# A change to a kernel

A Trainium2 kernel in raw Bass. Each change is traced through the code before it is run; then its result is given, and at the end why.

## The inputs

From the reference program:

~~~python
D_MODEL = 1024
BATCH = 1
SEQ = 1024
DEPTH = 1
DEC_BATCH = 8
DEC_SEQ = 8
PAST_LEN = 2048
PAGE_SIZE = 128
HEAD_DIM = 64
MLA_HEADS = 8
MLA_Q_RANK = 256
MLA_KV_RANK = 128
MLA_NOPE = 64
MLA_ROPE = 32
MLA_V = 64
DIL_HEADS = 8
DIL_PAIRS = ((128, 1), (512, 4), (2048, 16))
MAX_WINDOW = 2048
D_MIX = MLA_HEADS * MLA_V + DIL_HEADS * HEAD_DIM
IN_COLS = MLA_Q_RANK + MLA_KV_RANK + MLA_ROPE + 3 * DIL_HEADS * HEAD_DIM
D_FF = 2816
CONV_W = 3
ROPE_THETA = 10000.0
EPS = 1e-6
Q_BLOCK = 128
NEG = -1e30
MLA_SCALE = (MLA_NOPE + MLA_ROPE) ** -0.5
DIL_SCALE = HEAD_DIM ** -0.5
kernel_name = "hymba_mla_dilated_swa_convffn_step"
_drawn_inputs = setup_inputs
def setup_inputs(seed: int = 0) -> dict:
    key = jax.random.key(seed)
    ks = jax.random.split(key, 32)
    f32 = jnp.float32
    def nrm(k, shape, scale):
        return jax.random.normal(k, shape, f32) * scale
    def gain(k, shape):
        return 1.0 + 0.05 * jax.random.normal(k, shape, f32)
    n_pages = PAST_LEN // PAGE_SIZE
    n_pool = (DEC_BATCH * n_pages * 5) // 4
    w_buf = min(MAX_WINDOW, PAST_LEN)
    page_table = jax.random.permutation(ks[0], n_pool)[:DEC_BATCH * n_pages].reshape(DEC_BATCH, n_pages).astype(jnp.int32)
    return {
        "x_prompt": nrm(ks[1], (BATCH, SEQ, D_MODEL), 1.0),
        "x_sample": nrm(ks[2], (DEC_BATCH, DEC_SEQ, D_MODEL), 1.0),
        "cache_kv_latent": nrm(ks[3], (DEPTH, n_pool, PAGE_SIZE, MLA_KV_RANK), 1.0),
        "cache_k_rope": nrm(ks[4], (DEPTH, n_pool, PAGE_SIZE, MLA_ROPE), 1.0),
        "state_win_k": nrm(ks[5], (DEPTH, DEC_BATCH, w_buf, DIL_HEADS, HEAD_DIM), 1.0),
        "state_win_v": nrm(ks[6], (DEPTH, DEC_BATCH, w_buf, DIL_HEADS, HEAD_DIM), 1.0),
        "state_ffn_conv": nrm(ks[7], (DEPTH, DEC_BATCH, CONV_W - 1, D_FF), 1.0),
        "page_table": page_table,
        "g_attn": gain(ks[8], (DEPTH, D_MODEL)),
        "w_in": nrm(ks[9], (DEPTH, D_MODEL, IN_COLS), D_MODEL ** -0.5),
        "g_q_a": gain(ks[10], (DEPTH, MLA_Q_RANK)),
        "w_q_b": nrm(ks[11], (DEPTH, MLA_Q_RANK, MLA_HEADS * (MLA_NOPE + MLA_ROPE)), MLA_Q_RANK ** -0.5),
        "g_kv_a": gain(ks[12], (DEPTH, MLA_KV_RANK)),
        "w_uk": nrm(ks[13], (DEPTH, MLA_KV_RANK, MLA_HEADS * MLA_NOPE), MLA_KV_RANK ** -0.5),
        "w_uv": nrm(ks[14], (DEPTH, MLA_KV_RANK, MLA_HEADS * MLA_V), MLA_KV_RANK ** -0.5),
        "w_out": nrm(ks[15], (DEPTH, D_MIX, D_MODEL), D_MIX ** -0.5),
        "g_ffn": gain(ks[16], (DEPTH, D_MODEL)),
        "w_gate": nrm(ks[17], (DEPTH, D_MODEL, D_FF), D_MODEL ** -0.5),
        "w_up": nrm(ks[18], (DEPTH, D_MODEL, D_FF), D_MODEL ** -0.5),
        "conv_w": nrm(ks[19], (DEPTH, CONV_W, D_FF), CONV_W ** -0.5),
        "conv_b": nrm(ks[20], (DEPTH, D_FF), 0.01),
        "w_down": nrm(ks[21], (DEPTH, D_FF, D_MODEL), D_FF ** -0.5),
        "g_final": gain(ks[22], (D_MODEL,)),
    }
def setup_inputs(seed=0):
    import zlib
    import numpy as np
    out = dict(_drawn_inputs(seed))
    spreads = {}
    factors = {'cache_k_rope': 3.695, 'g_q_a': 8.0, 'conv_b': 8.0}
    for name, (base, spread) in spreads.items():
        noise = np.random.default_rng([zlib.crc32(name.encode()), seed]).standard_normal(out[name].shape)
        drawn = base * np.exp(spread * noise) if base else spread * noise
        out[name] = __import__('jax').numpy.asarray(drawn.astype(out[name].dtype))
    for name, factor in factors.items():
        out[name] = (out[name] * factor).astype(out[name].dtype)
    return out
~~~

## The kernel

This version passes the check below. Parts that the changes do not touch are left out, as marked.

~~~python
import concourse.bass as bass
from concourse import mybir
from contextlib import ExitStack
import numpy as np
F32 = mybir.dt.float32
F32R = mybir.dt.float32r
I32 = mybir.dt.int32
ALU = mybir.AluOpType
ACT = mybir.ActivationFunctionType
AX = mybir.AxisListType
P = 128
D_MODEL = 1024
SEQ = 1024
DEC_B = 8
DEC_T = 8
PAST = 2048
# ... lines 17 to 26 left out
EPS = 1e-6
NEG = -1e30
HUGE = 3e38
# ... lines 30 to 33 left out
PT = SEQ // P
NT = PT + 1
NS = DEC_B * DEC_T
TOK = SEQ + NS
KC = D_MODEL // P
HW = HEADS * HD
PAGES = PAST // PAGE
PAIRS = HEADS // 2
# ... lines 42 to 44 left out
GROUPS = ((0, G0), (G0, HW), (G0 + HW, HW), (G0 + 2 * HW, HW))
# ... lines 46 to 94 left out
    last = False
    def __init__(self, n, half, odd):
        self.n, self.half, self.odd = n, half, odd
        self.first = isinstance(n, int) and n == 0
        self.second = isinstance(n, int) and n == 1
# ... lines 100 to 102 left out
    def of(n):
        step = Step(n, n // 2, n % 2)
        if n:
            step.back = Step.of(n - 1)
        return step
def staged(eng, prep, main, count=NT, lead=None):
    turns = (count - 2) // 2
    if lead is None:
        prep(Step.of(0))
        prep(Step.of(1))
    else:
        lead()
    main(Step.of(0))
    with eng.Fori(0, turns) as it:
        for u in range(2):
            here = Step(it * 2 + (1 + u), it + u, (1 + u) % 2)
            ahead = Step(it * 2 + (2 + u), it + 1, u)
            ahead.back = here
            prep(ahead)
            main(here)
    for n in range(2 * turns + 1, count):
        here, ahead = Step.of(n), Step.of(n + 1)
        here.last = n == count - 1
        if not here.last:
            ahead.last = n + 1 == count - 1
            prep(ahead)
        main(here)
def project(nc, sem, io):
    ctx = ExitStack()
    with ctx:
        sb = lambda n, s, d=F32: ctx.enter_context(nc.sbuf_tensor(n, s, d))
        ps = lambda n, s: ctx.enter_context(nc.psum_tensor(n, s, F32))
# ... lines 135 to 162 left out
        xms, xrs, cms, crs, half, eps = (st[:, a:b] for a, b in ((0, 1), (1, 2), (2, 4), (4, 6), (6, 8), (8, 10)))
        zp = [ps(f"zp{g}", [P, 512]) for g in range(4)]
        xp = [ps(f"xp{i}", [P, 4, P]) for i in range(2)]
        cp = ps("cp", [P, 1024])
        S = {n: sem(n) for n in (
            "p_const wload0 wload1 wload2 wload3 xload0 xload1 rload0 rload1 w_hi w_lo p_half x_ms x_eps x_rs xn_ok xT_ps xT_hi xT_lo "
            "z0_ps z1_ps z2_ps z3_ps c_ms c_eps c_rs cn_ok cT_ps cT_hi cT_lo kr_a kr_ok d_a dq_ok dk_ok dv_ok "
            "q_ps q_nope q_a q_ok kv_ps k_nope k_rope v_ok "
            "o_c o_kr o_dq o_dk o_dv o_q o_k o_v sink").split()}
        wi = io["w_in"].rearrange("(k p) n -> p k n", p=P)
        loads = []
        for g, (c0, n) in enumerate(GROUPS):
# ... lines 175 to 193 left out
        block = ctx.enter_context(nc.Block())
# ... lines 195 to 263 left out
        def _(pool):
            nc.gpsimd.memset(half, -0.5).then_inc(S["p_half"], 1)
            nc.gpsimd.memset(eps, EPS).then_inc(S["p_half"], 1)
            pool.wait_ge(S["p_half"], 2)
            def rows_root(t):
                pool.wait_ge(S["x_ms"], t.n + 1)
                nc.gpsimd.tensor_tensor(xms, xms, eps[:, 0:1], ALU.add).then_inc(S["x_eps"], 1)
                pool.wait_ge(S["x_eps"], t.n + 1)
                nc.gpsimd.tensor_tensor(xrs, xms, half[:, 0:1], ALU.pow).then_inc(S["x_rs"], 1)
            def main(t):
                pool.wait_ge(S["c_ms"], t.n + 1)
                nc.gpsimd.tensor_tensor(cms, cms, eps, ALU.add).then_inc(S["c_eps"], 1)
                pool.wait_ge(S["c_eps"], t.n + 1)
                nc.gpsimd.tensor_tensor(crs, cms, half, ALU.pow).then_inc(S["c_rs"], 1)
                if not ends(t):
                    rows_root(t.after_next())
            def lead():
                rows_root(Step.of(0))
                rows_root(Step.of(1))
            staged(pool, lambda t: None, main, lead=lead)
# ... lines 284 to 340 left out
            def lead():
                square(Step.of(0))
                weights(0, 4)
                prep(Step.of(0))
                weights(4, 8)
                square(Step.of(1))
                prep(Step.of(1))
                weights(8, len(loads))
# ... lines 349 to 413 left out
            def lead():
                normalize(Step.of(0))
                weights(0, 4)
                prep(Step.of(0))
                weights(4, 8)
                normalize(Step.of(1))
                prep(Step.of(1))
                weights(8, len(loads))
# ... lines 422 to 434 left out
            def product(out, terms, done):
                n = len(terms) * 3
                i = 0
                for lh, ll, rh, rl in terms:
                    for a, b in ((lh, rh), (lh, rl), (ll, rh)):
                        last = nc.tensor.matmul(out, a, b, start=(i == 0), stop=(i == n - 1))
                        i += 1
                if done:
                    last.then_inc(S[done], 1)
# ... lines 444 to 479 left out
        self.banks = [ps(f"{tag}_bank{i}", [P, 512]) for i in range(count)]
        self.S = {n: sem(f"{tag}_{n}") for n in ("bank_ps", "bank_hi", "bank_d", "bank_a")}
        self.use, self.by, self.free, self.high = {}, [], {}, {}
# ... lines 483 to 485 left out
        self.by = [e for e, _ in used["tensor"]]
        self.use = {e: u for u, e in enumerate(self.by)}
        self.high = {e: n + 1 for n, e in enumerate(e for e, kind in used["scalar"] if kind == "hd")}
# ... lines 489 to 508 left out
        self.nc, self.io, self.kind, self.ring = nc, io, kind, ring
# ... lines 510 to 530 left out
        self.S = {n: sem(t(n)) for n in (
            "table q_in0 q_in1 k_in0 k_in1 v_in k_lo k_ok v_hi v_lo neg_go exp recip norm o_ps o_a o_d o_out0 o_out1 sink").split()}
# ... lines 533 to 598 left out
        for e, _ in E:
# ... lines 600 to 606 left out
        S, io, nc = self.S, self.io, self.nc
# ... lines 608 to 637 left out
    def gpsimd(self, pool, e):
        S, nc = self.S, self.nc
        if e[0] == "over":
            k = e[1]
            s = k % PT
            w = (s + 1) * P
            pool.wait_ge(S["recip"], k + 1)
            for h in range(2):
                p = self.pr[:, k % 2, h, 0:w]
                nc.gpsimd.tensor_scalar(p, p, self.rden[:, k % 2, h:h + 1], 1.0, ALU.mult, ALU.mult)\
                    .then_inc(S["norm"], 1)
        elif e[0] == "split_v":
            n = e[1]
            pool.wait_ge(S["v_in"], 16 * n + 16)
            if n >= 2:
                pool.wait_ge(S["o_ps"], (n - 1) * PT)
            vh, vl = self.vh[n % 2], self.vl[n % 2]
            nc.gpsimd.tensor_scalar(vh[:], self.vn[:], 1.0, 1.0, ALU.mult, ALU.mult).then_inc(S["v_hi"], 1)
            pool.wait_ge(S["v_hi"], n + 1)
            nc.gpsimd.tensor_tensor(vl[:], self.vn[:], vh[:].bitcast(F32), ALU.subtract).then_inc(S["v_lo"], 1)
    def scalar(self, act, e):
        S, R, nc = self.S, self.ring.S, self.nc
# ... lines 660 to 703 left out
        S, R, nc = self.S, self.ring.S, self.nc
# ... lines 705 to 756 left out
        S, R, nc = self.S, self.ring.S, self.nc
# ... lines 758 to 813 left out
class LatentSide:
    def __init__(self, nc, sem, sb, ps, io, prompt):
        self.nc, self.io = nc, io
# ... lines 817 to 847 left out
        self.S = {n: sem("m_" + n) for n in (
            "pages const q_in w_in new_in c_new0 c_new1 c_new2 qn_ok q3_h q3_l w_h w_l rw3_h rw3_l pre_h "
            "r3_h r3_l c_hi cs neg_go turn_go exp recip stored").split()}
# ... lines 851 to 899 left out
    def half(self, b):
        return slice(b % 2 * NS, b % 2 * NS + NS)
    def sync(self, sp, e):
        S, io = self.S, self.io
# ... lines 904 to 942 left out
        S, nc = self.S, self.nc
# ... lines 944 to 977 left out
        S, R, nc = self.S, self.ring.S, self.nc
# ... lines 979 to 1045 left out
    def vector(self, dve, e):
        S, R, nc = self.S, self.ring.S, self.nc
# ... lines 1048 to 1073 left out
        elif k in ("s", "s_new"):
# ... lines 1075 to 1077 left out
            if k == "s":
                src, tab, cols = bank[rows, :], self.zero[rows, 0:512], slice(512 * h, 512 * h + 512)
            else:
                src, tab, cols = bank[rows, 0:DEC_T], self.fresh[rows, :], slice(PAST, PAST + DEC_T)
# ... lines 1082 to 1087 left out
            low, at = HUGE, 0
            if k == "s":
                self.ring.done(dve, ("s", e[1] - 1) if h else ("s_new", b))
                low, at = self.st[rows, h:h + 1], h + 1
# ... lines 1092 to 1114 left out
    def tensor(self, pe, e):
        S, R, nc = self.S, self.ring.S, self.nc
        k = e[0]
        def product(out, terms):
            for i, (a, b) in enumerate(terms):
                last = nc.tensor.matmul(out, a, b, start=(i == 0), stop=(i == len(terms) - 1))
            return last
# ... lines 1122 to 1189 left out
        elif k in ("p", "p_new"):
# ... lines 1191 to 1195 left out
            if k == "p":
                for j in range(8):
                    at = (8 * e[2] + j) * P
# ... lines 1199 to 1217 left out
        elif k == "final":
            self.ring.done(pe, ("fold", DEC_B - 1))
            pe.wait_ge(S["w_l"], 1)
            for h in range(HEADS):
                cols = slice(h // 2 * P, h // 2 * P + P)
# ... lines 1223 to 1256 left out
def latent_attention(nc, sem, io):
    with ExitStack() as ctx:
        sb = lambda n, s, d=F32: ctx.enter_context(nc.sbuf_tensor(n, s, d))
        ps = lambda n, s: ctx.enter_context(nc.psum_tensor(n, s, F32))
# ... lines 1261 to 1266 left out
        block = ctx.enter_context(nc.Block())
        @block.sync
        def _(sp):
            for i, e in turns["sync"]:
                sides[i].sync(sp, e)
            for side in sides:
                side.sync_end(sp)
        @block.gpsimd
        def _(pool):
            for i, e in turns["gpsimd"]:
                sides[i].gpsimd(pool, e)
        @block.scalar
        def _(act):
            for i, e in turns["scalar"]:
                sides[i].scalar(act, e)
        @block.vector
        def _(dve):
            for i, e in turns["vector"]:
                sides[i].vector(dve, e)
        @block.tensor
        def _(pe):
            for i, e in turns["tensor"]:
                sides[i].tensor(pe, e)
class WindowSide:
    def __init__(self, nc, sem, sb, ps, io, prompt):
        self.nc, self.io = nc, io
# ... lines 1293 to 1310 left out
        self.SC, self.O = (ps(f"w_{n}_ps", [P, 512]) for n in "so")
        self.S = {n: sem("w_" + n) for n in (
            "const q_in k_in0 k_in1 k_in2 k_new0 k_new1 k_new2 v_in0 v_in1 v_new0 v_new1 pads neg_go turn_go "
            "qb s_ps s_free exp recip v_hi v_ok o_ps o_ok stored").split()}
        self.plan()
    KEYS = ((96, 96, 96, 96), (96 + DEC_T, 96, 96, 96), (P, P, P, P))
    AT = (0, 384, 776)
# ... lines 1318 to 1349 left out
    def half(self, b):
# ... lines 1351 to 1362 left out
        S, io = self.S, self.io
# ... lines 1364 to 1385 left out
    def gpsimd(self, pool, e):
        S, nc = self.S, self.nc
        if e[0] == "setup":
            for a in (*self.qb_h, *self.qb_l):
                nc.gpsimd.memset(a[:].bitcast(F32), 0.0).then_inc(S["pads"], 1)
        elif e[0] == "v_split":
            m = e[1]
            b, u = divmod(m, 3)
            pool.wait_ge(S[f"v_in{m % 2}"], 16 * (m // 2) + 16)
            if u == 1:
                pool.wait_ge(S[f"v_new{m % 2}"], 16 * len([x for x in range(m + 1) if x % 3 == 1 and x % 2 == m % 2]))
            if m >= 2:
                pool.wait_ge(S["o_ps"], m - 1)
            v, hi, lo = self.v[m % 2], self.v_h[m % 2], self.v_l[m % 2]
            parts = ([(FAR_ROWS, 0, 4)], [(FAR_ROWS + DEC_T, 0, 1), (FAR_ROWS, 1, 4)], [(P, 0, 4)])[u]
            for n, t0, t1 in parts:
                nc.gpsimd.tensor_scalar(hi[0:n, t0:t1], v[0:n, t0:t1], 1.0, 1.0, ALU.mult, ALU.mult).then_inc(S["v_hi"], 1)
            pool.wait_ge(S["v_hi"], m + 1 + (m + 2) // 3)
            for n, t0, t1 in parts:
                last = nc.gpsimd.tensor_tensor(lo[0:n, t0:t1], v[0:n, t0:t1], hi[0:n, t0:t1].bitcast(F32), ALU.subtract)
            last.then_inc(S["v_ok"], 1)
    def scalar(self, act, e):
        S, R, nc = self.S, self.ring.S, self.nc
# ... lines 1409 to 1411 left out
        elif e[0] == "q_block":
# ... lines 1413 to 1418 left out
            for qb, qT in ((self.qb_h[b % 2], self.qT_h), (self.qb_l[b % 2], self.qT_l)):
                block = qb[:, b % 2 * NS:].rearrange("p (i n) -> p i n", i=PAIRS)
# ... lines 1421 to 1447 left out
    def vector(self, dve, e):
        S, R, nc = self.S, self.ring.S, self.nc
# ... lines 1450 to 1459 left out
        elif e[0] == "score":
# ... lines 1461 to 1466 left out
            cols = slice(self.AT[u], self.AT[u] + w)
# ... lines 1468 to 1501 left out
    def tensor(self, pe, e):
        S, R, nc = self.S, self.ring.S, self.nc
# ... lines 1504 to 1510 left out
        elif e[0] == "k_turn":
# ... lines 1512 to 1518 left out
            at = 0
# ... lines 1520 to 1539 left out
        elif e[0] == "p_turn":
# ... lines 1541 to 1544 left out
            for t in range((8, 4)[i]):
                u = 2 if i else t // 4
                at = self.AT[u] + sum(self.KEYS[u][:t % 4])
# ... lines 1548 to 1570 left out
def dilated_attention(nc, sem, io):
    with ExitStack() as ctx:
        sb = lambda n, s, d=F32: ctx.enter_context(nc.sbuf_tensor(n, s, d))
        ps = lambda n, s: ctx.enter_context(nc.psum_tensor(n, s, F32))
        ring = Ring(nc, sem, ps, "l", 5)
        prompt = PromptSide(nc, sem, sb, ps, io, 1, ring)
        sample = WindowSide(nc, sem, sb, ps, io, prompt)
# ... lines 1578 to 1580 left out
        block = ctx.enter_context(nc.Block())
        @block.sync
        def _(sp):
            for i, e in turns["sync"]:
                sides[i].sync(sp, e)
            for side in sides:
                side.sync_end(sp)
        @block.gpsimd
        def _(pool):
            for i, e in turns["gpsimd"]:
                sides[i].gpsimd(pool, e)
        @block.scalar
        def _(act):
            for i, e in turns["scalar"]:
                sides[i].scalar(act, e)
        @block.vector
        def _(dve):
            for i, e in turns["vector"]:
                sides[i].vector(dve, e)
        @block.tensor
# ... lines 1601 to 1649 stand in the diff
            def main(t):
                pool.wait_ge(S["ms"], t.n + 1)
# ... lines 1652 to 1667 stand in the diff
                    act.wait_ge(S["x_ps"], t.n * 2)
# ... lines 1669 to 1674 stand in the diff
                    act.wait_ge(S["x_ps"], t.n * 2 + (i + 1))
                    n = P if not t.last else NS
# ... lines 1677 to 1693 stand in the diff
                    dve.wait_ge(S["x_in"], 32)
                    dve.wait_ge(S["const"], 16)
                    dve.wait_ge(S["pad"], 1)
                dve.wait_ge(S["m_ps"], t.n + 1)
                h = acc[:, bass.ds(t.n, 1), :].rearrange("p a d -> p (a d)")
                nc.vector.tensor_tensor(h, mp[t.odd][:], h, ALU.add).then_inc(S["h_ok"], 1)
                dve.wait_ge(S["rs"], t.n + 1)
                nc.vector.scalar_tensor_tensor(out=hn, in0=h, scalar=rs, in1=g[:], op0=ALU.mult,
                                               op1=ALU.mult).then_inc(S["hn_ok"], 1)
                if not ends(t):
                    split(t.after_next())
                for i in range(2):
                    dve.wait_ge(S["x_hi"], t.n * 2 + (i + 1))
                    n = P if not t.last else NS
                    cols = bass.ds(t.n * P, n)
                    nc.vector.tensor_tensor(hT_l[:, 4 * i:4 * i + 4, cols], xp[i][:, :, 0:n],
                                            hT_h[:, 4 * i:4 * i + 4, cols].bitcast(F32),
# ... lines 1711 to 1738 stand in the diff
                        pe.wait_ge(S["x_lo"], t.n * 2 - (1 - i))
# ... lines 1740 to 1747 stand in the diff
    LASTS = (DEC_B + 1) * (CONV_W - 1)
# ... lines 1749 to 1785 stand in the diff
            with eng.Fori(1, ITER - 1) as i:
# ... lines 1787 to 1794 stand in the diff
                    sp.wait_ge(S[n + "_lo"], f)
                sp.dma_start(w_raw[n][:], wsrc[n][:, :, bass.ds(f * P, P)]).then_inc(S[n + "_in"], 16)
            def load_d(i, start=False):
                if not start:
# ... lines 1799 to 1805 stand in the diff
            sp.dma_start(rows[taps:taps + CONV_W, :], io["conv_w"]).then_inc(S["rows"], 16)
            sp.dma_start(rows[taps + CONV_W:COEF, :], io["conv_b"]).then_inc(S["rows"], 16)
            def body(i, start=False):
                load("g", i * 2 + 1)
                load("u", i * 2 + 1)
                load_d(i, start)
                load("g", i * 2 + 2)
                load("u", i * 2 + 2)
# ... lines 1814 to 1817 left out
            def tail(i):
                for t in range(NT):
                    sp.wait_ge(S["y_ok"], t + 1)
                    dst, n = (io["y_prompt"][t * P:(t + 1) * P, :], P) if t < PT else (io["y_sample"], NS)
                    sp.dma_start(dst, (gc, sg)[t % 2][0:n, 0:D_MODEL]).then_inc(S[f"out{t % 2}"], 16)
                sp.wait_ge(S["last_ev"], (FC + 3) // 4)
                sp.dma_start(io["p_ffn_conv"], rows[0:CONV_W - 1, :]).then_inc(S["out"], 16)
                sp.dma_start(io["s_ffn_conv"], rows[CONV_W - 1:LASTS, :]).then_inc(S["out"], 16)
                for n, k in (("out", 2), ("out0", (NT + 1) // 2), ("out1", NT // 2)):
# ... lines 1827 to 1843 stand in the diff
            def move(i):
                n = (PAST - DEC_T) // MOVES
                for src, dst in (("state_win_k", "s_win_k"), ("state_win_v", "s_win_v")):
                    pool.dma_start(io[dst][:, bass.ds(i * n, n), :], io[src][:, bass.ds(i * n + DEC_T, n), :])\
                        .then_inc(io["moved"], 16)
            def body(i):
                split("g", i * 2 + 1)
                split("u", i * 2 + 1)
                split_d(i)
                move(i)
# ... lines 1854 to 1861 stand in the diff
                split("u", i * 2 + 1)
                split_d(i)
            def tail(i):
                for t in range(NT):
                    pool.wait_ge(S["ms"], t + 1)
                    nc.gpsimd.tensor_tensor(ms[t], ms[t], eps, ALU.add).then_inc(S["eps"], 1)
# ... lines 1868 to 1875 stand in the diff
            def chunk(i, c, more, down):
                f = i * 2 + c
# ... lines 1878 to 1880 left out
                act.wait_ge(S["g_ps"], f + 1)
# ... lines 1882 to 1884 left out
                nc.scalar.activation(gc[:, 0:MAIN], gp[:, 0:MAIN], ACT.Identity, scale=w2, bias=b).then_inc(S["sink"], 1)
# ... lines 1886 to 1891 left out
                nc.scalar.copy(l[:, 0:CONV_W - 1], gsp[:, SAMPLE - CONV_W + 1:SAMPLE]).then_inc(S["sink"], 1)
# ... lines 1893 to 1898 left out
                if not start:
                    act.wait_ge(S["a_lo"], f)
                nc.scalar.activation(sg[:], gc[:], ACT.Silu).then_inc(S["silu"], 1)
                if more:
                    act.wait_ge(S["u_ps"], f + 1)
                    high("u", f + 1)
# ... lines 1905 to 1907 left out
                nc.scalar.copy(a_hi[:, c, 0:TOK], sg[:]).then_inc(S["a_hi"], 1)
                if c == 0:
# ... lines 1910 to 1917 stand in the diff
                chunk(0, 0, True, False)
# ... lines 1919 to 1925 left out
            def tail(i):
                for t in range(NT):
# ... lines 1928 to 1930 left out
                    nc.scalar.activation((gc, sg)[t % 2][:, 0:D_MODEL], acc[:, t, :], ACT.Square, scale=D_MODEL ** -0.5,
                                         accum_out=ms[t]).then_inc(S["ms"], 1)
                for q in range((FC + 3) // 4):
                    n = min(4, FC - 4 * q)
                    act.wait_ge(S["last_ps"], q + 1)
                    src = (gp, gp, up, up)[q % 4][:, (q % 2) * 512:(q % 2) * 512 + n * P]
# ... lines 1937 to 1944 stand in the diff
                        n = i * DT + (2 * t + h - DT + 1)
                        dve.wait_ge(S["d_ps"], n)
                        a = acc[:, t, h * 512:(h + 1) * 512]
                        nc.vector.tensor_tensor(a, dp[h][:], a, ALU.add).then_inc(S["d_add"], 1)
                    yield t
            def chunk(i, c, down):
# ... lines 1951 to 1975 left out
                nc.vector.tensor_tensor(sg[:, 0:MAIN], up[:, 0:MAIN], sg[:, 0:MAIN], ALU.mult).then_inc(S["mul"], 1)
                dve.wait_ge(S["a_hi"], f + 1)
                nc.vector.tensor_tensor(a_lo[:, c, 0:TOK], sg[:], a_hi[:, c, 0:TOK].bitcast(F32), ALU.subtract)\
                    .then_inc(S["a_lo"], 1)
# ... lines 1980 to 1984 left out
            def tail(i):
                def last(t):
                    dve.wait_ge(S["rs"], t + 1)
                    nc.vector.scalar_tensor_tensor(out=(gc, sg)[t % 2][:, 0:D_MODEL], in0=acc[:, t, :], scalar=rs[t],
# ... lines 1989 to 1991 left out
                        last(t - 1)
# ... lines 1993 to 2000 stand in the diff
                if not (isinstance(f, int) and f == 0):
                    pe.wait_ge(S[free], f)
                    if n == "g":
                        pe.wait_ge(S["copied"], f)
                for k in range(KC):
                    for i, (w, x) in enumerate(((w_hi, hT_h), (w_hi, hT_l), (w_lo, hT_h))):
                        s, e = k == 0 and i == 0, k == KC - 1 and i == 2
                        for c0, c1 in ((0, 512), (512, MAIN)):
# ... lines 2009 to 2014 stand in the diff
                for t in range(NT):
                    for h in range(2):
# ... lines 2017 to 2019 left out
                        for c in range(2):
                            for j, (a, w) in enumerate(((a_hi, d_hi), (a_hi, d_lo), (a_lo, d_hi))):
                                last = nc.tensor.matmul(dp[h][:], a[:, c, t * P:(t + 1) * P],
                                                        w[:, c, h * 512:(h + 1) * 512], start=(c == 0 and j == 0),
# ... lines 2024 to 2038 stand in the diff
            def body(i):
                product("g", i * 2)
                product("u", i * 2)
                down(i)
                product("g", i * 2 + 1)
                product("u", i * 2 + 1)
            def tail(i):
                down(i)
                for q in range((FC + 3) // 4):
# ... lines 2048 to 2050 left out
                    for j in range(n):
                        dst = (gp, gp, up, up)[q % 4][0:LASTS, (q % 2) * 512 + j * P:(q % 2) * 512 + (j + 1) * P]
                        last = nc.tensor.transpose(dst, lasts[:, 4 * q + j, :], ident[:])
                    last.then_inc(S["last_ps"], 1)
            first(0)
            body(1)
# ... lines 2057 to 2072 stand in the diff
                    used.append(own.enter_context(nc.semaphore(name)))
                    return used[-1]
                phase(nc, sem, io)
# ... lines 2076 to 2114 left out
    arrays, io = {}, {}
# ... lines 2116 to 2119 left out
        io[name] = ap.rearrange(_VIEWS[name]) if name in _VIEWS else ap
    for name, shape in _OUTS:
        ap = nc.dram_tensor(f"out_{name}", shape, F32, kind="ExternalOutput").ap()
        io[name] = ap.rearrange(_VIEWS[name])
    for name, shape in _SCRATCH.items():
        io[name] = nc.dram_tensor(f"scratch_{name}", shape, F32, kind="Internal").ap()
# ... lines 2126 to 2128 left out
~~~

## The check

Each version is built for the chip and then run in the instruction-level simulator with its race detector on. The run must end, and the outputs must be finite and agree with the reference within bounds. A version can fail by a data race, a semaphore race, a deadlock, NaN or inf, wrong values, a read of memory that it has not written, or a refusal by the build. The simulator fills memory that was never written with NaN and refuses most reads of bytes that still belong to an earlier tile.

## Change 1, to the kernel above

~~~diff
--- before.py
+++ after.py
@@ -1601,49 +1601,46 @@
         def _(pe):
             for i, e in turns["tensor"]:
                 sides[i].tensor(pe, e)
-def output_projection(nc, sem, io):
-    acc, hT_h, hT_l = io["acc"], io["hT_h"], io["hT_l"]
-    ctx = ExitStack()
-    with ctx:
+def output_projection(nc, sem, io, banks, ahead):
+    acc, hT_h, hT_l, wide, turn = io["acc"], io["hT_h"], io["hT_l"], banks["wide"], banks["turn"]
+    with ExitStack() as ctx:
         sb = lambda n, s, d=F32: ctx.enter_context(nc.sbuf_tensor(n, s, d))
-        ps = lambda n, s: ctx.enter_context(nc.psum_tensor(n, s, F32))
         wh = sb("o_wh", [P, KC, D_MODEL], F32R)
         wl = sb("o_wl", [P, KC, D_MODEL], F32R)
         work = sb("o_work", [P, 2, D_MODEL])
         stage = work[:, 0, :].rearrange("p (k t) -> p k t", k=KC)
         hn = work[:, 1, :]
+        second = hn.rearrange("p (k t) -> p k t", k=KC)
         oT_h = [sb(f"o_th{i}", [P, KC, P], F32R) for i in range(2)]
         oT_l = [sb(f"o_tl{i}", [P, KC, P], F32R) for i in range(2)]
         g = sb("o_g", [P, D_MODEL])
         ident = io["ident_sb"]
         st = sb("o_st", [P, 4])
         ms, rs, half, eps = (st[:, i:i + 1] for i in range(4))
-        mp = [ps(f"o_m{i}", [P, D_MODEL]) for i in range(2)]
-        xp = [ps(f"o_x{i}", [P, 4, P]) for i in range(2)]
+        mp = wide
+        xp = [t[:].rearrange("p (k n) -> p k n", k=4) for t in turn]
         S = {n: sem("o_" + n) for n in (
             "const x_in w_in0 w_in1 w_in2 w_in3 w_in4 w_in5 w_in6 w_in7 t_in w_hi w_lo t_hi t_lo m_ps h_ok ms eps rs hn_ok x_ps x_hi x_lo c_half pad").split()}
         ends = lambda t: isinstance(t.n, int) and t.n > NT - 3
-        block = ctx.enter_context(nc.Block())
-        @block.sync
-        def _(sp):
+        def sync(sp):
             w = io["w_out"].rearrange("(k p) n -> p k n", p=P)
             def load(t, cols, n):
-                if not t.first:
+                if not t.first and not t.second:
                     sp.wait_ge(S["t_lo"], t.n)
-                sp.dma_start(stage[:, :, 0:n], io["s_o"].rearrange("k p t -> p k t")[:, :, cols]).then_inc(S["t_in"], 16)
+                sp.dma_start((second if t.second else stage)[:, :, 0:n], io["s_o"].rearrange("k p t -> p k t")[:, :, cols]).then_inc(S["t_in"], 16)
             load(Step.of(0), slice(0, P), P)
+            load(Step.of(1), slice(P, 2 * P), P)
             for k in range(KC):
                 sp.dma_start(acc[:, k, :], w[:, k, :]).then_inc(S[f"w_in{k}"], 16)
             sp.dma_start(g[:], io["g_ffn"].partition_broadcast(P)).then_inc(S["const"], 16)
+            ahead["sync"](sp)
             sp.dma_start(acc[0:NS, PT, :], io["x_sample"]).then_inc(S["x_in"], 16)
-            load(Step.of(1), slice(P, 2 * P), P)
             sp.wait_ge(S["w_lo"], KC)
             sp.dma_start(acc[:, 0:PT, :], io["x_prompt"].rearrange("(t p) d -> p t d", p=P)).then_inc(S["x_in"], 16)
             with sp.Fori(2, PT) as n:
                 load(Step(n, None, None), bass.ds(n * P, P), P)
             load(Step.of(PT), slice(SEQ, TOK), NS)
-        @block.gpsimd
-        def _(pool):
+        def gpsimd(pool):
             nc.gpsimd.memset(half, -0.5).then_inc(S["c_half"], 1)
             nc.gpsimd.memset(eps, EPS).then_inc(S["c_half"], 1)
             pool.wait_ge(S["c_half"], 2)
@@ -1652,16 +1649,16 @@
                 nc.gpsimd.tensor_tensor(ms, ms, eps, ALU.add).then_inc(S["eps"], 1)
                 pool.wait_ge(S["eps"], t.n + 1)
                 nc.gpsimd.tensor_tensor(rs, ms, half, ALU.pow).then_inc(S["rs"], 1)
+            ahead["gpsimd"](pool)
             main(Step.of(0))
             with pool.Fori(1, NT) as n:
                 main(Step(n, None, None))
-        @block.scalar
-        def _(act):
+        def scalar(act):
             def split(t):
                 act.wait_ge(S["t_in"], t.n * 16 + 16)
                 if not t.first and not t.second:
                     act.wait_ge(S["m_ps"], t.n - 1)
-                nc.scalar.copy(oT_h[t.odd][:], stage).then_inc(S["t_hi"], 1)
+                nc.scalar.copy(oT_h[t.odd][:], second if t.second else stage).then_inc(S["t_hi"], 1)
             def main(t):
                 act.wait_ge(S["h_ok"], t.n + 1)
                 if not t.first:
@@ -1669,6 +1666,8 @@
                     act.wait_ge(S["rs"], t.n)
                 nc.scalar.activation(hn, acc[:, bass.ds(t.n, 1), :].rearrange("p a d -> p (a d)"), ACT.Square,
                                      scale=D_MODEL ** -0.5, accum_out=ms).then_inc(S["ms"], 1)
+                if t.last:
+                    ahead["scalar_last"](act)
                 if not ends(t):
                     split(t.after_next())
                 for i in range(2):
@@ -1677,17 +1676,16 @@
                     nc.scalar.copy(hT_h[:, 4 * i:4 * i + 4, bass.ds(t.n * P, n)], xp[i][:, :, 0:n]).then_inc(S["x_hi"], 1)
             def lead():
                 split(Step.of(0))
+                split(Step.of(1))
                 for k in range(KC):
                     act.wait_ge(S[f"w_in{k}"], 16)
                     nc.scalar.copy(wh[:, k, :], acc[:, k, :]).then_inc(S["w_hi"], 1)
-                split(Step.of(1))
+                ahead["scalar"](act)
             staged(act, lambda t: None, main, lead=lead)
-        @block.vector
-        def _(dve):
-            nc.vector.memset(acc[NS:P, PT, :], 0.0).then_inc(S["pad"], 1)
+        def vector(dve):
             def split(t):
                 dve.wait_ge(S["t_hi"], t.n + 1)
-                nc.vector.tensor_tensor(oT_l[t.odd][:], stage, oT_h[t.odd][:].bitcast(F32),
+                nc.vector.tensor_tensor(oT_l[t.odd][:], second if t.second else stage, oT_h[t.odd][:].bitcast(F32),
                                         ALU.subtract).then_inc(S["t_lo"], 1)
             def main(t):
                 if t.first:
@@ -1711,28 +1709,45 @@
                                             ALU.subtract).then_inc(S["x_lo"], 1)
             def lead():
                 split(Step.of(0))
+                split(Step.of(1))
                 for k in range(KC):
                     dve.wait_ge(S["w_hi"], k + 1)
                     nc.vector.tensor_tensor(wl[:, k, :], acc[:, k, :], wh[:, k, :].bitcast(F32),
                                             ALU.subtract).then_inc(S["w_lo"], 1)
-                split(Step.of(1))
+                ahead["vector"](dve)
+                nc.vector.memset(acc[NS:P, PT, :], 0.0).then_inc(S["pad"], 1)
             staged(dve, lambda t: None, main, lead=lead)
-        @block.tensor
-        def _(pe):
+        def tensor(pe):
+            def part(t, k, c):
+                cols = slice(c * 512, c * 512 + 512)
+                for i, (a, b) in enumerate(((oT_h, wh), (oT_h, wl), (oT_l, wh))):
+                    last = nc.tensor.matmul(mp[t.odd][:, cols], a[t.odd][:, k, :], b[:, k, cols],
+                                            start=(k == 0 and i == 0), stop=(k == KC - 1 and i == 2))
+                return last
             def prep(t):
                 pe.wait_ge(S["t_lo"], t.n + 1)
-                if not t.first and not t.second:
-                    pe.wait_ge(S["h_ok"], t.n - 1)
+                pe.wait_ge(S["h_ok"], t.n - 1)
                 for c in range(2):
-                    cols = slice(c * 512, c * 512 + 512)
                     for k in range(KC):
-                        if t.first and c == 0:
+                        last = part(t, k, c)
+                last.then_inc(S["m_ps"], 1)
+            LAG = 3
+            def lead():
+                for k in range(KC + LAG):
+                    for t, at in ((Step.of(0), k), (Step.of(1), k - LAG)):
+                        if not 0 <= at < KC:
+                            continue
+                        if at == 0:
+                            pe.wait_ge(S["t_lo"], t.n + 1)
+                        if t.first:
                             pe.wait_ge(S["w_lo"], k + 1)
-                        for i, (a, b) in enumerate(((oT_h, wh), (oT_h, wl), (oT_l, wh))):
-                            last = nc.tensor.matmul(mp[t.odd][:, cols], a[t.odd][:, k, :], b[:, k, cols],
-                                                    start=(k == 0 and i == 0), stop=(k == KC - 1 and i == 2))
-                last.then_inc(S["m_ps"], 1)
+                        for c in range(2):
+                            last = part(t, at, c)
+                        if at == KC - 1:
+                            last.then_inc(S["m_ps"], 1)
             def main(t):
+                if t.last:
+                    ahead["tensor"](pe)
                 pe.wait_ge(S["hn_ok"], t.n + 1)
                 for i in range(2):
                     if not t.first:
@@ -1740,8 +1755,9 @@
                     for k in range(4):
                         last = nc.tensor.transpose(xp[i][:, k, :], hn[:, (4 * i + k) * P:(4 * i + k + 1) * P], ident[:])
                     last.then_inc(S["x_ps"], 1)
-            staged(pe, prep, main)
-def gated_mlp(nc, sem, io):
+            staged(pe, prep, main, lead=lead)
+        return S, sync, gpsimd, scalar, vector, tensor
+def gated_mlp(nc, sem, io, ctx, gate, banks, ahead, O):
     acc, hT_h, hT_l = io["acc"], io["hT_h"], io["hT_l"]
     PAD = NT * P
     COEF = DEC_B * (CONV_W - 1) + CONV_W + 1
@@ -1749,37 +1765,35 @@
     ITER = FC // 2
     MAIN = 832
     REST, SAMPLE = TOK - MAIN, SEQ - MAIN
-    ctx = ExitStack()
-    with ctx:
+    if True:
         sb = lambda n, s, d=F32: ctx.enter_context(nc.sbuf_tensor(n, s, d))
-        ps = lambda n, s: ctx.enter_context(nc.psum_tensor(n, s, F32))
         w_raw = {n: sb(f"f_{n}raw", [P, KC, P]) for n in "gu"}
-        w_hi = {n: sb(f"f_{n}h", [P, KC, P], F32R) for n in "gu"}
-        w_lo = {n: sb(f"f_{n}l", [P, KC, P], F32R) for n in "gu"}
+        w_hi = {"g": gate[0], "u": sb("f_uh", [P, KC, P], F32R)}
+        w_lo = {"g": gate[1], "u": sb("f_ul", [P, KC, P], F32R)}
+        first_raw = acc[:, PT, :].rearrange("p (k n) -> p k n", k=KC)
         d_raw = sb("f_draw", [P, 2, D_MODEL])
         d_hi = sb("f_dh", [P, 2, D_MODEL], F32R)
         d_lo = sb("f_dl", [P, 2, D_MODEL], F32R)
-        a_hi = sb("f_ah", [P, 2, PAD], F32R)
-        a_lo = sb("f_al", [P, 2, PAD], F32R)
-        gc = sb("f_gc", [P, TOK])
-        sg = sb("f_sg", [P, TOK])
         gx = sb("f_gx", [P, DEC_B, DEC_T + CONV_W - 1])
         rows = sb("f_rows", [COEF, D_FF])
         coef = sb("f_coef", [P, FC, COEF])
         lasts = sb("f_lasts", [P, FC, LASTS])
         g = sb("f_g", [P, D_MODEL])
+        gc = sb("f_gc", [P, TOK])
+        sg = sb("f_sg", [P, TOK])
+        a_hi = sb("f_ah", [P, 2, PAD], F32R)
+        a_lo = sb("f_al", [P, 2, PAD], F32R)
         ident = io["ident_sb"]
         st = sb("f_st", [P, 2 * NT + 2])
         ms, rs = ([st[:, a * NT + t:a * NT + t + 1] for t in range(NT)] for a in range(2))
         half, eps = st[:, 2 * NT:2 * NT + 1], st[:, 2 * NT + 1:2 * NT + 2]
-        gp, up = ps("f_gp", [P, SEQ]), ps("f_up", [P, SEQ])
-        gsp, usp = ps("f_gsp", [P, 512]), ps("f_usp", [P, 512])
-        dp = [ps(f"f_dp{i}", [P, 512]) for i in range(2)]
+        up, gp = banks["wide"]
+        gsp, usp = banks["rest"]
+        dp = banks["turn"]
         S = {n: sem("f_" + n) for n in (
             "const rows g_in u_in d_in g_hi u_hi d_hi g_lo u_lo d_lo g_ps u_ps d_ps coef_ps coef copied gx_ok tap1 conv "
             "conv_s1 conv_s silu mul_s mul a_hi a_lo d_add pad c_half ms eps rs y_ok out out0 out1 last_ps last_ev sink").split()}
         DT = NT * 2
-        block = ctx.enter_context(nc.Block())
         taps = DEC_B * (CONV_W - 1)
         def sweep(eng, first, body, end, tail):
             first(0)
@@ -1787,8 +1801,7 @@
                 body(i)
             end(ITER - 1)
             tail(ITER)
-        @block.sync
-        def _(sp):
+        def sync(sp):
             wsrc = {"g": io["w_gate"].rearrange("(k p) n -> p k n", p=P), "u": io["w_up"].rearrange("(k p) n -> p k n", p=P)}
             def load(n, f, start=False):
                 if not start:
@@ -1799,7 +1812,7 @@
                     sp.wait_ge(S["d_lo"], i)
                 sp.dma_start(d_raw[:], io["w_down"].rearrange("(f p) n -> p f n", p=P)[:, bass.ds(i * 2, 2), :])\
                     .then_inc(S["d_in"], 16)
-            load("g", 0, True)
+            sp.wait_ge(O["m_ps"], NT)
             load("u", 0, True)
             sp.dma_start(g[:], io["g_final"].partition_broadcast(P)).then_inc(S["const"], 16)
             sp.dma_start(rows[0:taps, :], io["state_ffn_conv"]).then_inc(S["rows"], 16)
@@ -1827,17 +1840,19 @@
                     sp.wait_ge(S[n], 16 * k)
                 sp.wait_ge(io["moved"], io["moves"])
             sweep(sp, lambda i: body(i, True), body, end, tail)
-        @block.gpsimd
-        def _(pool):
-            nc.gpsimd.memset(half, -0.5).then_inc(S["c_half"], 1)
-            nc.gpsimd.memset(eps, EPS).then_inc(S["c_half"], 1)
-            for c in range(2):
-                for a in (a_hi, a_lo):
-                    nc.gpsimd.memset(a[:, c, TOK:PAD].bitcast(F32), 0.0).then_inc(S["pad"], 1)
+        def gpsimd(pool):
             def split(n, f):
                 pool.wait_ge(S[n + "_hi"], f + 1)
                 nc.gpsimd.tensor_tensor(w_lo[n][:], w_raw[n][:], w_hi[n][:].bitcast(F32), ALU.subtract)\
                     .then_inc(S[n + "_lo"], 1)
+            split("u", 0)
+            nc.gpsimd.memset(half, -0.5).then_inc(S["c_half"], 1)
+            nc.gpsimd.memset(eps, EPS).then_inc(S["c_half"], 1)
+            pool.wait_ge(O["m_ps"], NT)
+            pool.wait_ge(O["x_ps"], 2 * NT)
+            for c in range(2):
+                for a in (a_hi, a_lo):
+                    nc.gpsimd.memset(a[:, c, TOK:PAD].bitcast(F32), 0.0).then_inc(S["pad"], 1)
             def split_d(i):
                 pool.wait_ge(S["d_hi"], i + 1)
                 nc.gpsimd.tensor_tensor(d_lo[:], d_raw[:], d_hi[:].bitcast(F32), ALU.subtract).then_inc(S["d_lo"], 1)
@@ -1854,8 +1869,6 @@
                 split("g", i * 2 + 2)
                 split("u", i * 2 + 2)
             def first(i):
-                split("g", 0)
-                split("u", 0)
                 body(0)
             def end(i):
                 split("g", i * 2 + 1)
@@ -1868,8 +1881,7 @@
                     pool.wait_ge(S["eps"], t + 1)
                     nc.gpsimd.tensor_tensor(rs[t], ms[t], half, ALU.pow).then_inc(S["rs"], 1)
             sweep(pool, first, body, end, tail)
-        @block.scalar
-        def _(act):
+        def scalar(act):
             def high(n, f):
                 act.wait_ge(S[n + "_in"], f * 16 + 16)
                 nc.scalar.copy(w_hi[n][:], w_raw[n][:]).then_inc(S[n + "_hi"], 1)
@@ -1910,8 +1922,6 @@
                     act.wait_ge(S["d_in"], i * 16 + 16)
                     nc.scalar.copy(d_hi[:], d_raw[:]).then_inc(S["d_hi"], 1)
             def first(i):
-                high("g", 0)
-                high("u", 0)
                 act.wait_ge(S["coef_ps"], 1)
                 nc.scalar.copy(coef[:].rearrange("p f n -> p (f n)"), usp[:, 0:FC * COEF]).then_inc(S["coef"], 1)
                 act.wait_ge(S["coef"], 1)
@@ -1937,8 +1947,7 @@
                     last = nc.scalar.copy(rows[0:LASTS, q * 512:q * 512 + n * P], src[0:LASTS])
                     last.then_inc(S["last_ev"], 1)
             sweep(act, first, body, end, tail)
-        @block.vector
-        def _(dve):
+        def vector(dve):
             def adds(i):
                 for t in range(NT):
                     for h in range(2):
@@ -1993,8 +2002,7 @@
                 last(NT - 1)
             dve.wait_ge(S["const"], 16)
             sweep(dve, pair(False), pair(True), pair(True), tail)
-        @block.tensor
-        def _(pe):
+        def tensor(pe):
             def product(n, f):
                 out, outs, free, done = {"g": (gp, gsp, "conv", "g_ps"), "u": (up, usp, "mul", "u_ps")}[n]
                 pe.wait_ge(S[n + "_lo"], f + 1)
@@ -2009,6 +2017,12 @@
                             nc.tensor.matmul(out[:, c0:c1], w[n][:, k, :], x[:, k, c0:c1], start=s, stop=e)
                         last = nc.tensor.matmul(outs[:, 0:REST], w[n][:, k, :], x[:, k, MAIN:TOK], start=s, stop=e)
                 last.then_inc(S[done], 1)
+            def first_gate(out, c0, c1):
+                for k in range(KC):
+                    for i, (w, x) in enumerate(((w_hi, hT_h), (w_hi, hT_l), (w_lo, hT_h))):
+                        last = nc.tensor.matmul(out, w["g"][:, k, :], x[:, k, c0:c1], start=(k == 0 and i == 0),
+                                                stop=(k == KC - 1 and i == 2))
+                return last
             def down(i):
                 pe.wait_ge(S["a_lo"], i * 2)
                 pe.wait_ge(S["d_lo"], i)
@@ -2024,15 +2038,17 @@
                                                         stop=(c == 1 and j == 2))
                         last.then_inc(S["d_ps"], 1)
             def first(i):
-                pe.wait_ge(S["const"], 16)
                 pe.wait_ge(S["rows"], 48)
-                pe.wait_ge(S["pad"], 4)
                 for f in range(FC):
                     last = nc.tensor.transpose(usp[:, f * COEF:(f + 1) * COEF], rows[:, f * P:(f + 1) * P],
                                                ident[0:COEF, 0:COEF])
                 last.then_inc(S["coef_ps"], 1)
-                product("g", 0)
+                pe.wait_ge(O["x_lo"], 2 * NT)
+                first_gate(gsp[:, 0:REST], MAIN, TOK).then_inc(S["g_ps"], 1)
+                pe.wait_ge(S["const"], 16)
+                pe.wait_ge(S["pad"], 4)
                 pe.wait_ge(S["coef"], 1)
+                pe.wait_ge(O["h_ok"], NT)
                 product("u", 0)
                 product("g", 1)
                 product("u", 1)
@@ -2057,16 +2073,70 @@
             with pe.Fori(2, ITER) as i:
                 body(i)
             tail(ITER)
-PHASES = (project, latent_attention, dilated_attention,
-          output_projection, gated_mlp)
+        def sync_ahead(sp):
+            sp.dma_start(first_raw, io["w_gate"].rearrange("(k p) n -> p k n", p=P)[:, :, 0:P]).then_inc(S["g_in"], 16)
+            sp.wait_ge(S["g_lo"], 1)
+        def gpsimd_ahead(pool):
+            pool.wait_ge(S["g_hi"], 1)
+            nc.gpsimd.tensor_tensor(w_lo["g"][:], first_raw, w_hi["g"][:].bitcast(F32), ALU.subtract).then_inc(S["g_lo"], 1)
+        def scalar_ahead(act):
+            act.wait_ge(S["g_in"], 16)
+            nc.scalar.copy(w_hi["g"][:], first_raw).then_inc(S["g_hi"], 1)
+        def scalar_last(act):
+            act.wait_ge(S["u_in"], 16)
+            nc.scalar.copy(w_hi["u"][:], w_raw["u"][:]).then_inc(S["u_hi"], 1)
+        def vector_ahead(dve):
+            dve.wait_ge(S["g_lo"], 1)
+        def tensor_ahead(pe):
+            pe.wait_ge(S["g_lo"], 1)
+            pe.wait_ge(O["h_ok"], PT)
+            pe.wait_ge(O["x_lo"], 2 * PT - 2)
+            for k in range(KC):
+                for i, (w, x) in enumerate(((w_hi, hT_h), (w_hi, hT_l), (w_lo, hT_h))):
+                    for c0, c1 in ((0, 512), (512, MAIN)):
+                        nc.tensor.matmul(gp[:, c0:c1], w["g"][:, k, :], x[:, k, c0:c1], start=(k == 0 and i == 0),
+                                         stop=(k == KC - 1 and i == 2))
+        ahead.update({"sync": sync_ahead, "gpsimd": gpsimd_ahead, "scalar": scalar_ahead, "scalar_last": scalar_last,
+                      "vector": vector_ahead, "tensor": tensor_ahead})
+        return sync, gpsimd, scalar, vector, tensor
+def output_and_mlp(nc, sem, io):
+    with ExitStack() as ctx:
+        sb = lambda n, s, d=F32: ctx.enter_context(nc.sbuf_tensor(n, s, d))
+        ps = lambda n, s: ctx.enter_context(nc.psum_tensor(n, s, F32))
+        io = {**io, "acc": sb("acc", [P, NT, D_MODEL]), "hT_h": sb("hT_h", [P, KC, TOK], F32R),
+              "hT_l": sb("hT_l", [P, KC, TOK], F32R)}
+        gate = sb("f_gh", [P, KC, P], F32R), sb("f_gl", [P, KC, P], F32R)
+        banks = {"wide": [ps(f"wide{i}", [P, SEQ]) for i in range(2)], "turn": [ps(f"turn{i}", [P, 512]) for i in range(2)],
+                 "rest": [ps(f"rest{i}", [P, 512]) for i in range(2)]}
+        ahead = {}
+        O, *out = output_projection(nc, sem, io, banks, ahead)
+        mlp = gated_mlp(nc, sem, io, ctx, gate, banks, ahead, O)
+        block = ctx.enter_context(nc.Block())
+        @block.sync
+        def _(sp):
+            out[0](sp)
+            mlp[0](sp)
+        @block.gpsimd
+        def _(pool):
+            out[1](pool)
+            mlp[1](pool)
+        @block.scalar
+        def _(act):
+            out[2](act)
+            mlp[2](act)
+        @block.vector
+        def _(dve):
+            out[3](dve)
+            mlp[3](dve)
+        @block.tensor
+        def _(pe):
+            out[4](pe)
+            mlp[4](pe)
+PHASES = (project, latent_attention, dilated_attention, output_and_mlp)
 def hybrid_decoder_step(nc, io):
     with ExitStack() as ctx:
         io = {**io, "ident_sb": ctx.enter_context(nc.sbuf_tensor("ident_sb", [P, P], F32)), "moved": ctx.enter_context(nc.semaphore("moved")), "moves": 16 * 2 * MOVES}
         for phase in PHASES:
-            if phase is output_projection:
-                io["acc"] = ctx.enter_context(nc.sbuf_tensor("acc", [P, NT, D_MODEL], F32))
-                for n in ("hT_h", "hT_l"):
-                    io[n] = ctx.enter_context(nc.sbuf_tensor(n, [P, KC, TOK], F32R))
             with ExitStack() as own:
                 used = []
                 def sem(name):
~~~

### Trace

1. Hunks in order.
 - `output_projection`: PSUM comes from shared `wide`/`turn`. `second` is a view of `hn`. `load(1)` now follows `load(0)` directly. `ahead["sync"]` precedes the x_sample DMA. `split(1)` moves to the front of the ACT and DVE leads, and the pad memset moves to the end of the DVE lead. PE gets a lead that interleaves tiles 0 and 1. Hooks are called in leads and in the last `main`.
 - `gated_mlp`: the gate weights live in an outer `gate`. `first_raw` views `acc[:, PT, :]`. `gc`, `sg`, `a_hi` and `a_lo` move later in SBUF. PSUM is shared. `load("u", 0)` comes after `O["m_ps"]` reaches NT. Gate chunk 0 is split between `tensor_ahead` and `first_gate`.
 - `output_and_mlp`: one Block, with both programs back to back on each queue.

2. Space. Outer bytes per partition: ident 512, acc 36864, hT 2 x 34816 = 69632, gate 8192. Output part: 32768 + 32768 + 8192 + 16384 + 4096 + 16 = 94224. The sum is 209424, against about 208 KiB usable, so it fits by about 3.3 KiB. The MLP part is about 85 KiB, smaller than 92 KiB. PSUM: wide 4 banks, turn 2, rest 2, which is exactly 8.

3. Do MLP tensors overwrite output tensors too early? The output ExitStack closes before `gated_mlp` allocates, so they share addresses. Relative to the base: `o_wh` 0-32K, `o_wl` 32-64K, stage 64-68K, `hn` 68-72K, oT 72-88K. MLP: raws 0-8K, `f_uh`/`f_ul` 8-16K, d 16-40K, rows to about 51K, `f_g` to about 59K, gc/sg to about 67K, a_hi/a_lo to about 85K, then `f_st`.
 - DMAs follow `sp.wait_ge(O["m_ps"], NT)`, so the matmul reads of wh/wl are finished.
 - The `half`/`eps` memsets land in oT_l[1] and precede the pool's own `O["m_ps"]` wait. However, `split("u", 0)` first waits `u_hi`, which follows `u_in`, which follows SP's `m_ps` wait. Ordered.
 - The `a_hi` pads can meet `hn`. `pool.wait_ge(O["x_ps"], 2 * NT)` covers the last transposes.

4. Is `first_raw` safe? The DMA writes acc[:, 8, :]. ACT reads it (`g_hi`), and the pool waits `g_hi`, reads it and raises `g_lo`. SP waits `g_lo` before x_sample, and DVE waits `g_lo` before the pad memset of partitions 64-127. DMA and memset touch disjoint partitions. All readers precede both writers; closed.

5. Does that SP wait deadlock? `g_lo` needs ACT's lead: t_in 32 and w_in0..7, all issued earlier on SP. DVE's lead then raises `w_lo` 8, and x_prompt follows. No cycle.

6. PSUM hand-over. `up` is wide[0] and `gp` is wide[1]. Tile 7 uses wide[1] and tile 8 wide[0]. `tensor_ahead` waits `h_ok` 8 before writing gp, so tile 7's bank has been read. `product("u", 0)` follows `h_ok` 9. `gsp`/`usp` are unused by the projection. `turn` is written by `down` only after PE has waited `x_lo` 18.

7. Does `tensor_ahead` read finished columns? `x_lo` 14 means tiles 0..6, or 896 columns; it reads to 832. `first_gate` reads 832..1088 after `x_lo` 18. DVE waits `x_hi` before each `x_lo`, so hT_h is covered too. `scalar_last` in ACT's main(8) needs `m_ps` 9, signalled by prep(8), which PE issues before main(7); no cycle.

8. PE lead. With LAG 3, at k = 3 tile 1 starts after `t_lo` 2, and its `w_lo` values up to 1 are already met. Tile 0 signals at k = 7 and tile 1 at k = 10. For tile 2, prep waits `h_ok` 1. `hn` as `second` is overwritten only after `h_ok` 1, which needs `m_ps` 1, which on PE comes after the `t_lo` 2 wait. Closed.

9. The loads themselves. In the old code `load` had `if not t.first: sp.wait_ge(S["t_lo"], t.n)`, so load(1) started only after tile 0 had been split and t_in was at 16. The new condition is `if not t.first and not t.second`. SP issues load(0) into `stage` and load(1) into `second` with no wait between, and both do `.then_inc(S["t_in"], 16)`.

10. Who waits on it? ACT's `split(Step.of(0))` does `act.wait_ge(S["t_in"], 16)` and then reads `stage`. Can the value 16 be met by anything but load(0)? Two DMAs can be in flight, and their sum runs to 32. The Trainium skill page on DMA says that up to 16 engines post their parts independently, that DMAs on one issuing queue do not complete in FIFO order, and that two in-flight DMAs sharing one semaphore can satisfy a threshold before the first has landed. Separate destinations protect the bytes from overwriting but do not separate the counts. The step-1 wait, `t_in` 32, needs both and is sound; the 16 wait is not.

11. Does anything else order load(0) before load(1)? Nothing stands between the two calls on SP, and ACT checks no other semaphore before the copy. The neighbours use one semaphore per in-flight DMA (`w_in0`..`w_in7`), while `x_in` is awaited only at its total of 32. From tile 2 the loads regain `t_lo` waits: load(2) needs `t_lo` 2, hence t_in 32, and load(3) needs `t_lo` 3. The exposure is the first pair only.

12. Forecast. Address reuse, bank hand-over and the early gate product all close. The fault is the `t_in` wait for 16, which increments of load(0) or load(1) can meet. It stands on every schedule, because no instruction separates the two issues. The unlanded read of `stage` is its consequence and would be the data-race form, but the ambiguous wait is met first. A semaphore race report is expected.

Verdict before the run: it fails with a semaphore race (chance of passing: 7 in 100).

### Result

The version failed with a semaphore race.

~~~text
SemaphoreRace: Activation (I-15059) waits for semaphore $127 o_t_in >= 16, which can be met by SP (I-14817) (incremented it to 16) and also by SP (I-14818) (incremented it to 32): on hardware the wait may pass after either.
~~~

## Trying a fix

Steps 9 to 11 found this. I-15059 is the `split(Step.of(0))` wait for `t_in` >= 16; I-14817 and I-14818 are load(0) and load(1). Tile 1 needs its own semaphore, which keeps both loads in flight; later `t_in` targets then drop by 16.

~~~diff
--- before.py
+++ after.py
@@ -1621,5 +1621,5 @@
         xp = [t[:].rearrange("p (k n) -> p k n", k=4) for t in turn]
         S = {n: sem("o_" + n) for n in (
-            "const x_in w_in0 w_in1 w_in2 w_in3 w_in4 w_in5 w_in6 w_in7 t_in w_hi w_lo t_hi t_lo m_ps h_ok ms eps rs hn_ok x_ps x_hi x_lo c_half pad").split()}
+            "const x_in w_in0 w_in1 w_in2 w_in3 w_in4 w_in5 w_in6 w_in7 t_in t_in1 w_hi w_lo t_hi t_lo m_ps h_ok ms eps rs hn_ok x_ps x_hi x_lo c_half pad").split()}
         ends = lambda t: isinstance(t.n, int) and t.n > NT - 3
         def sync(sp):
@@ -1628,5 +1628,6 @@
                 if not t.first and not t.second:
                     sp.wait_ge(S["t_lo"], t.n)
-                sp.dma_start((second if t.second else stage)[:, :, 0:n], io["s_o"].rearrange("k p t -> p k t")[:, :, cols]).then_inc(S["t_in"], 16)
+                sp.dma_start((second if t.second else stage)[:, :, 0:n], io["s_o"].rearrange("k p t -> p k t")[:, :, cols])\
+                    .then_inc(S["t_in1" if t.second else "t_in"], 16)
             load(Step.of(0), slice(0, P), P)
             load(Step.of(1), slice(P, 2 * P), P)
@@ -1656,5 +1657,8 @@
         def scalar(act):
             def split(t):
-                act.wait_ge(S["t_in"], t.n * 16 + 16)
+                if t.second:
+                    act.wait_ge(S["t_in1"], 16)
+                else:
+                    act.wait_ge(S["t_in"], 16 if t.first else t.n * 16)
                 if not t.first and not t.second:
                     act.wait_ge(S["m_ps"], t.n - 1)
~~~

Only load(0) can now meet `t_in` 16: load(2) waits `t_lo` 2, which follows both splits. Tile n from 2 on is the n-th load on `t_in`, so its target is 16n, ending at 128 for tile 8. The new risks are an off-by-one in that count and one more semaphore; both look sound. A fault in the shared banks or reused SBUF addresses that this race hid remains the larger risk. Chance of passing: 85 in 100.

The patched version passed the check.

The pass confirms that separate counts for tiles 0 and 1 remove the race, and that the reduced targets on `t_in` let the run end with right values; the patched version was not run on a chip. It is no proof of the shared addresses or banks on a chip. The patch cures the fault: both first loads stay in flight, and one more semaphore is all it costs. The printed code shows no second place to mend.

## Why change 1 failed

The rule is that when DMAs in flight together share a semaphore, a wait for less than their total does not tell which of them has landed. It comes from the message and the Trainium skill's DMA page, which says that such a wait was observed on trn2 to pass while data was still stale. A chip would be exposed to the same harm. Before the change, load(1) first waited `t_lo` for 1, which follows ACT's copy of tile 0.

The trace in hindsight. Steps 9 to 11 decided it, and they hold. Step 1 is loose in saying that hooks are called in leads and in the last `main`, since `ahead["sync"]` and `ahead["gpsimd"]` are called outside any lead. The space sum of 209424 bytes and the margin of about 3.3 KiB hold. The patched version keeps the shared addresses, the PSUM hand-over, the `first_raw` order and the LAG of 3 that steps 2 to 8 closed, so its pass agrees with those closures in the simulator. Step 12's possible data race on `stage` did not appear in the message; the semaphore finding came first. The MLP sizes in steps 2 and 3 use `FC`, whose definition is not printed; the deciding steps rest on printed lines.

To carry over. When a change drops a wait so that two DMAs are in flight together, check whether both increment the same semaphore. If so, a wait for the first count no longer identifies the first DMA, even when their destinations differ.
